# A change to a kernel

A Trainium2 kernel in raw Bass. Each change is traced through the code before it is run; then its result is given, and at the end why.

## The inputs

From the reference program:

~~~python
D_MODEL = 1024
BATCH = 1
SEQ = 512
DEPTH = 2
GRID_W = 64
CTX_LEN = 256
HEAD_DIM = 64
ATTN_HEADS = 8
KV_HEADS = 2
Q_PER_KV = ATTN_HEADS // KV_HEADS
ATTN_WIDTH = ATTN_HEADS * HEAD_DIM
KV_WIDTH = KV_HEADS * HEAD_DIM
WINDOW = 128
BLOCK = 128
FOURIER_GROUPS = 4
FOURIER_GROUP_DIM = 64
FOURIER_WIDTH = FOURIER_GROUPS * FOURIER_GROUP_DIM
CONV_GROUPS = 4
CONV_WIDTH = 256
CONV_TAPS = 3
MIX_WIDTH = ATTN_WIDTH + FOURIER_WIDTH + CONV_WIDTH
PROJ_SIZES = (ATTN_WIDTH, KV_WIDTH, KV_WIDTH, ATTN_WIDTH,
              FOURIER_WIDTH, FOURIER_WIDTH,
              CONV_WIDTH, CONV_WIDTH, CONV_WIDTH, CONV_WIDTH)
PROJ_WIDTH = 2 * ATTN_WIDTH + 2 * KV_WIDTH + 2 * FOURIER_WIDTH + 4 * CONV_WIDTH
ROPE_FREQS = HEAD_DIM // 4
ROPE_BASE = 10000.0
NORM_EPS = 1e-6
A_HEADS = 6
A_PAIRS = ((128, 1), (512, 4), (2048, 16))
B_HEADS = 4
B_QK_DIM = 32
B_V_DIM = 2 * B_QK_DIM
C_HEADS = 6
C_Q_LORA = 256
C_KV_LORA = 128
C_NOPE = 64
C_ROPE = 32
C_V = 64
ROPE_THETA = 10000.0
def setup_inputs(seed=0):
    out = dict(first_inputs(seed))
    for name, value in second_inputs(seed + 1).items():
        if name != "x":
            out[name + "_2"] = value
    return out
def setup_inputs(seed=0):
    import zlib
    import numpy as np
    out = dict(_drawn_inputs(seed))
    spreads = {}
    factors = {'b_mod': 2.918,
     'sink': 8.0,
     'conv_b': 8.0,
     'q_norm_g_2': 8.0,
     'kv_norm_g_2': 8.0,
     'diff_lambda_2': 7.142,
     'subln_g_2': 6.466}
    for name, (base, spread) in spreads.items():
        noise = np.random.default_rng([zlib.crc32(name.encode()), seed]).standard_normal(out[name].shape)
        drawn = base * np.exp(spread * noise) if base else spread * noise
        out[name] = __import__('jax').numpy.asarray(drawn.astype(out[name].dtype))
    for name, factor in factors.items():
        out[name] = (out[name] * factor).astype(out[name].dtype)
    return out
~~~

## The kernel

This version passes the check below. Parts that the changes do not touch are left out, as marked.

~~~python
from contextlib import ExitStack
import numpy as np
import concourse.bass as bass
from concourse import mybir
F32 = mybir.dt.float32
F32R = mybir.dt.float32r
ALU = mybir.AluOpType
ACT = mybir.ActivationFunctionType
AX_X = mybir.AxisListType.X
P = 128
D = 1024
KD = D // P
# ... lines 13 to 51 left out
def _rows(name, l, row, col, k, n, to=0, pitch=None):
# ... lines 53 to 110 left out
        for name, l, row, col, k, c, to, pitch in parts:
# ... lines 112 to 122 left out
        self.sem = ctx.enter_context(nc.semaphore(name))
        self.seen = seen.setdefault(name, {})
        self.count = 0
    def nth(self, key, by=1):
        self.count += by
        self.seen[key] = self.count
        return by
    def name_latest(self, key):
        self.seen[key] = self.count
    def at(self, key):
        return self.seen.get(key, 1)
# ... lines 134 to 206 left out
def _program(nc, I, out, seen):
    ctx = ExitStack()
    with ctx:
        base = -(-nc.sbuf_base // 64) * 64
        names = {}
        def at(name, shape, off, dt=F32):
            n = 4 * int(np.prod(shape[1:]))
            assert base + off + n <= nc.sbuf_usable_end, (name, off, n)
            names[name] = (off, n)
            return nc.alloc_sbuf_tensor_at(name, shape, dt, offset=base + off)
# ... lines 217 to 377 left out
        ps = ctx.enter_context(nc.psum_tensor("ps", [P, 8, 512], F32))
# ... lines 379 to 407 left out
        s_pt_b = Signal(nc, ctx, seen, "pt_b")
# ... lines 409 to 423 left out
        s_kr_all = Signal(nc, ctx, seen, "kr_all")
# ... lines 425 to 434 left out
        s_mixed = Signal(nc, ctx, seen, "mixed")
# ... lines 436 to 490 left out
        s_turned = Signal(nc, ctx, seen, "turned")
# ... lines 492 to 578 left out
        def units2():
            def unit(kind, h, i, q, k, v, mask, at_col):
                n, w = P * (i + 1), HD if kind == "b" else VW
                return dict(kind=kind, head=h, i=i, n=n, q=q[:, P * i:P * i + P], k=k[:, 0:n], vs=[v[:, j, w * h:w * h + w] for j in range(i + 1)],
                            mask=mask[:, 384 - P * i:SEQ], col=at_col + HD * h, second=False, first=False)
            pairs, others = [], []
            for h in range(B_HEADS):
                for i in SLOT_ORDER:
                    two = [unit("b", h, i, bq[:, 2 * h + m, :], bk[:, 2 * h + m, :], vb, strip(A_HEADS + h), 384) for m in range(2)]
                    two[0]["first"], two[1]["second"] = True, True
                    pairs.append(two)
            for h in range(C_HEADS):
                others += [unit("c", h, i, qc[0:QC, h, :], kc[0:QC, h, :], vc, strips_g[:, 0, :], 640) for i in SLOT_ORDER]
            for h in range(A_HEADS):
                others += [unit("a", h, i, qa[:, h, :], K_TWICE[h], va, strip(h), 0) for i in (SLOT_ORDER if h < A_HEADS - 1 else (3, 2, 1, 0))]
            u = [x for two in pairs[:EARLY // 2] for x in two]
            done = 0
            for n, two in enumerate(pairs[EARLY // 2:]):
                upto = (n + 1) * 34 // len(pairs[EARLY // 2:])
                u += two + others[done:upto]
                done = upto
            u += others[done:]
            ranks = []
            for i, x in enumerate(u):
                x["rank"] = None
                if not x["first"]:
                    x["rank"] = len(ranks)
                    ranks.append(i)
                x["sum"] = 4 * (dict(a=0, b=A_HEADS, c=A_HEADS + B_HEADS)[x["kind"]] + x["head"]) + x["i"]
            return u, ranks
        N_S, N_T, N_B = 3, 3, 5
        S_BANKS, T_BANKS, OUT_BANKS = (4, 6, 0), (2, 1, 3), (7, 5)
        UNITS, RANKS = units2()
        STEPS = len(UNITS) + N_B - 1
        FROM = N_B
        LOADS_FROM = EARLY + N_B + 1
        def probs_of(i):
            return strips[:, B_HEADS + EARLY_AT[i], :] if i < EARLY else sc2[(i - EARLY) % N_B]
        LAST = len(RANKS) - 1
        SCORED_LAST = {(u["kind"], u["head"]): i for i, u in enumerate(UNITS)}
        def turns(step):
            i = step - (N_B - 1)
            return UNITS[i]["rank"] if 0 <= i < len(UNITS) else None
        turn_step = {turns(step): step for step in range(STEPS)}
        last_of = {}
        for r, i in enumerate(RANKS):
            last_of[UNITS[i]["kind"], UNITS[i]["head"]] = r
        GROUPS, MIXED, group_of = [[]], {}, {}
        for r, i in enumerate(RANKS):
            if len(GROUPS) == 1 and len(GROUPS[0]) == XT or len([q for q in GROUPS[-1] if UNITS[RANKS[q]]["kind"] != "b"]) == XT:
                GROUPS.append([])
            GROUPS[-1].append(r)
            group_of[r] = len(GROUPS) - 1
        for g, ranks in enumerate(GROUPS):
            singles = 0
            for r in ranks:
                u = UNITS[RANKS[r]]
                if u["kind"] != "b":
                    a = VW * u["i"]
                elif g == 0:
                    a = HD * u["i"]
                else:
                    a, singles = VW * XT + HD * singles, singles + 1
                MIXED[r] = OUT_BANKS[g % 2], a
                assert a + VW <= 512
            heads = {(UNITS[RANKS[r]]["kind"], UNITS[RANKS[r]]["head"]) for r in ranks if g == 0 or UNITS[RANKS[r]]["kind"] != "b"}
            assert len(heads) == 1
        assert all(len(group) >= XT for group in GROUPS) and len(GROUPS) % 2 == 1 and GROUPS[-1][-1] == LAST
        def pt_place(y, r):
            u, landing = UNITS[RANKS[r]], raw_of((y, "up"))
            if u["kind"] == "b":
                where, a = ((pt_rows, 768), (landing, 1792), (pt_vc, 0), (landing, 1280))[u["i"]]
            elif group_of[r] % 2 == 0:
                where, a = landing, (1152, 896, 512, 0)[u["i"]]
            else:
                where, a = ((pt_rows, 640), (pt_rows, 384), (pt_rows, 0), (pt_cos, 0))[u["i"]]
            return where[:, a:a + u["n"]]
        def pt_free(r):
            u = UNITS[RANKS[r]]
            if u["kind"] == "b":
                before = [group_of[q] for q in range(r) if UNITS[RANKS[q]]["kind"] == "b" and UNITS[RANKS[q]]["i"] == u["i"]]
# ... lines 660 to 666 stand in the diff
        chunk_heads = {k: [("a", 2 * k), ("a", 2 * k + 1)] if k < 3 else [("b", 2 * (k - 3)), ("b", 2 * (k - 3) + 1)] if k < 5
                       else [("c", 2 * (k - 5)), ("c", 2 * (k - 5) + 1)] for k in range(KD)}
        turn_at = {}
        for k in (5, 6, 7, 0, 1, 2):
            e = max(out_step[w] for w in chunk_heads[k])
            if e + 4 < STEPS:
                turn_at[e + 2] = k
        REST = [k for k in (0, 1, 2, 3, 4) if k not in turn_at.values()]
        assert REST == [2, 3, 4]
        AB = (4, 6, 1, 3, 4, 6)
        BB = {"bq": (1, 3), "bk": (5, 7)}
        CB = {"kn": (6, 1, 3), "qn": (0, 4, 6)}
        VCB = (2, 1, 3, 5)
        ROTB = (5, 7)
        TURNED = {}
        for step in range(STEPS):
            if turns(step) is not None:
                TURNED["unit", turns(step)] = T_BANKS[len(TURNED) % N_T]
            if step in turn_at:
                TURNED["chunk", turn_at[step]] = T_BANKS[len(TURNED) % N_T]
        def bank_of(y, what, t):
            if what == "h":
                return 2 * (t % 2)
            return 2 * ((t + 2) % 4) if y == DEPTH else 2 * t
        CTX_BANKS = (4, 5, 0, 1)
        SIDES = (2, 3, 0, 1)
        EARLY1 = 4
        def score_at(i):
            return 1024 * (i % 2)
        def slots(y):
            return sc, pt, 1024, (2, 2, 2, 4)
        def turned_at(i):
            return (4 * 512, 6 * 512 - P)[i % 2]
        def mixed_at(i):
            return 7 * 512 + HD * (i % 2)
        assert PLAIN == SPLIT and all(split_at[(DEPTH + l, "down", 0)] == split_at[(DEPTH + l, "ff", 0)] + PLAIN for l in range(DEPTH))
        QUADS = {"A11": 0, "A12": 1, "A21": 2, "A22": 3}
        USED_BY = {"A11": "P1", "S2": "P6", "S3": "P7", "A12": "P2", "S4": "P3", "A22": "P4", "S1": "P5"}
        MAIN, EXT = ("A11", "S2", "S3", "A12"), ("S4", "A22", "S1")
        RB = ((4, 5, 2), (3, 6, 7))
        SUM_BANK = {"S1": 0, "S2": 1, "S4": 0, "S3": 1}
        def piece_of(y, j, name):
            i = split_at[(y, "ff", j % PLAIN)] % SPLIT
            if name in MAIN:
                a = PIECE * MAIN.index(name)
                return w_hi[:, i, a:a + PIECE], w_lo[:, i, a:a + PIECE]
            n = EXT.index(name)
            return ext_hi[:, j % 2, n, :], ext_lo[:, j % 2, n, :]
        def quad_of(y, j, name):
            a = PIECE * QUADS[name]
            return raw_of((y, "ff", j))[:, a:a + PIECE]
        def columns_of(block, t):
            return block[:, :, P * (t % 2):P * (t % 2) + P]
        def turned_block(g, t):
            return B[("G11", "G12", "G21", "G22")[2 * g + t // 2]]
        block = ctx.enter_context(nc.Block())
        @block.sync
        def _(sp):
            for half in range(2):
                t = 2 * half
                sp.dma_start(res[:, t:t + 2, :], I["x"][0, t * P:(t + 2) * P, :].rearrange("(t p) d -> p t d", p=P)).then_inc(s_x_landed[half].sem, 16)
            for n, (what, _) in enumerate(stream):
                if what == Q0:
                    sp.dma_start(raw_q0[:], I["tiles"][n, :, :]).then_inc(s_q0_landed.sem, 16)
                    continue
                if place[what] >= RAW:
                    before = ring[place[what] - RAW]
                    if before in FIRST:
                        sp.wait_ge(s_mm.sem, s_mm.at(("tile", before)))
                    elif before in WEIGHED:
                        sp.wait_ge(s_weigh.sem, s_weigh.at(before))
                    elif by_blocks(before):
                        sp.wait_ge(s_pool_piece.sem, s_pool_piece.at((before, "A22")))
                        sp.wait_ge(s_sum.sem, s_sum.at((before, "S3")))
                    else:
                        sp.wait_ge(s_tile_lo.sem, s_tile_lo.at(before))
                    if before[1] == "up":
                        sp.wait_ge(s_mixed.sem, s_mixed.at((before[0], len(GROUPS) - 1)))
                if what == WEIGHED[0]:
                    for dst, src in consts:
# ... lines 747 to 784 left out
        def _(pool):
# ... lines 786 to 846 left out
            for i, what in enumerate(splits):
# ... lines 848 to 866 left out
                if what[1:] == ("o", 0, 0):
# ... lines 868 to 870 left out
                    pool.tensor_tensor(kc[R, 0, :], qr[R, 1, :], tmp_c[R, 1, :], ALU.add).then_inc(s_kr_all.sem, s_kr_all.nth((what[0], 0)))
                    pool.wait_ge(s_kr_all.sem, s_kr_all.at((what[0], 0)))
                    for h in range(1, C_HEADS):
                        pool.tensor_copy(kc[R, h, :], kc[R, 0, :]).then_inc(s_kr_all.sem, s_kr_all.nth((what[0], h)))
                    pool.wait_ge(s_kr_all.sem, s_kr_all.at((what[0], C_HEADS - 1)))
# ... lines 876 to 892 left out
        def _(act):
# ... lines 894 to 997 left out
            def exp_units(y, units, at_step):
                s_, t_, width, (n_s, n_t, n_o, n_b) = slots(y)
                assert n_b == EARLY1
                for p in range(len(units) // 2):
                    if EARLY1 - 1 <= 2 * p + 2 < len(units):
                        exp1(y, units, 2 * p + 2)
                    for i in (2 * p, 2 * p + 1):
                        n, o0 = P * len(units[i]["vs"]), turned_at(i)
                        act.wait_ge(s_turned.sem, s_turned.at((y, i)))
                        if i >= 2:
                            act.wait_ge(s_mixed.sem, s_mixed.at((y, i - 2)))
# ... lines 1009 to 1277 left out
            for l in range(DEPTH):
# ... lines 1279 to 1336 left out
                def exp2(i):
                    u = UNITS[i]
                    p_ = probs_of(i)[:, 0:u["n"]]
                    act.wait_ge(s_scored.sem, s_scored.at((y, i)))
                    if u["kind"] == "b":
# ... lines 1342 to 1371 left out
                for step in range(FROM, STEPS):
                    r = turns(step)
                    if r is not None:
                        if not copied_by_vector(r):
                            act.wait_ge(s_turned.sem, s_turned.at((y, r)))
                            if pt_free(r) is not None:
                                act.wait_ge(s_mixed.sem, s_mixed.at((y, pt_free(r))))
                            act.activation(pt_place(y, r), ps[:, TURNED["unit", r], 0:UNITS[RANKS[r]]["n"]], ACT.Copy).then_inc(s_pt.sem, s_pt.nth((y, r)))
                    if step == FROM:
                        exp2(EARLY + 1)
                    if EARLY + 2 <= step < len(UNITS):
# ... lines 1383 to 1389 left out
                    if step - 1 in turn_at:
                        k = turn_at[step - 1]
                        act.wait_ge(s_aot.sem, s_aot.at((y, k)))
                        act.activation(g_hi[:, CHUNKS.index(k), :], ps[:, TURNED["chunk", k], :], ACT.Copy).then_inc(s_hi.sem, s_hi.nth((y, "m", k)))
                root((y, "sub"), 0, 16)
                split_next()
                act.wait_ge(s_mixed.sem, s_mixed.at((y, len(GROUPS) - 1)))
# ... lines 1397 to 1468 left out
        def _(pe):
# ... lines 1470 to 1529 left out
            def attend(y, units):
                s_, t_, width, (n_s, n_t, n_o, n_b) = slots(y)
                pairs = len(units) // 2
                for p in range(pairs + 1):
                    if p > 0:
# ... lines 1535 to 1545 left out
                        m.then_inc(s_mixed.sem, s_mixed.nth((y, two[0])))
                        s_mixed.name_latest((y, two[1]))
                    if p < pairs:
# ... lines 1549 to 1559 left out
                        m.then_inc(s_turned.sem, s_turned.nth((y, two[0])))
                        s_turned.name_latest((y, two[1]))
# ... lines 1562 to 1879 left out
            for l in range(DEPTH):
# ... lines 1881 to 1942 left out
                def score(i):
                    u, b = UNITS[i], S_BANKS[i % N_S]
                    pe.wait_ge(*emptied[b])
                    emptied[b] = s_scored.after((y, i))
                    if u["kind"] == "c":
                        pe.wait_ge(s_roped.sem, s_roped.at((y, 1)))
                        pe.wait_ge(s_kr_all.sem, s_kr_all.at((y, u["head"])))
                        pe.wait_ge(s_proj.sem, s_proj.at((y, "qn", 2, 1)))
                    if u["kind"] == "a":
# ... lines 1952 to 2015 left out
                def turn_chunk(k, b):
# ... lines 2017 to 2020 left out
                    else:
                        pe.wait_ge(s_o_out.sem, s_o_out.at((y, max(group_of[last_of[w]] for w in chunk_heads[k]))))
# ... lines 2023 to 2025 left out
                def mix(g):
                    kinds = {UNITS[RANKS[r]]["kind"] for r in GROUPS[g]}
# ... lines 2028 to 2034 left out
                    for r in GROUPS[g]:
                        u, (b, a), turned = UNITS[RANKS[r]], MIXED[r], pt_place(y, r)
                        if copied_by_vector(r):
                            pe.wait_ge(s_pt_b.sem, s_pt_b.at((y, r)))
# ... lines 2039 to 2044 left out
                    m.then_inc(s_mixed.sem, s_mixed.nth((y, g)))
                for i in range(EARLY + 2, EARLY + N_S):
                    score(i)
                for step in range(FROM, STEPS):
                    if EARLY + N_S <= step < len(UNITS):
                        score(step)
                    r = turns(step)
                    if r is not None:
                        i, b = RANKS[r], TURNED["unit", r]
                        if UNITS[i]["second"]:
# ... lines 2055 to 2058 left out
                        emptied[b] = s_pt_b.after((y, r)) if copied_by_vector(r) else s_pt.after((y, r))
                        for j in range(len(UNITS[i]["vs"])):
                            m = pe.transpose(ps[:, b, P * j:P * j + P], probs_of(i)[:, P * j:P * j + P], ident[:])
                        m.then_inc(s_turned.sem, s_turned.nth((y, r)))
                        if r - 2 in (group[-1] for group in GROUPS):
                            mix(group_of[r - 2])
                    if step in turn_at:
                        turn_chunk(turn_at[step], TURNED["chunk", turn_at[step]])
# ... lines 2067 to 2100 left out
                def half_rows(j, half, turned=None):
# ... lines 2102 to 2108 left out
                    for c, key in enumerate(("gate", "ffup")):
# ... lines 2110 to 2114 left out
                        if c == 0 and turned is not None:
# ... lines 2116 to 2197 left out
        def _(dve):
# ... lines 2199 to 2208 left out
            def attend(y, units, first):
# ... lines 2210 to 2221 left out
                def rows_out(i):
                    o0 = mixed_at(i)
                    dve.wait_ge(s_mixed.sem, s_mixed.at((y, i)))
# ... lines 2225 to 2230 left out
                for p in range(len(units) // 2):
                    for i in (2 * p + EARLY1, 2 * p + EARLY1 + 1):
                        if i < len(units):
                            dve.wait_ge(s_turned.sem, s_turned.at((y, i - n_b)))
# ... lines 2235 to 2551 left out
            for l in range(DEPTH):
# ... lines 2553 to 2593 left out
                def scored(i):
                    u = UNITS[i]
# ... lines 2596 to 2599 left out
                def pair(i):
                    u = UNITS[i]
# ... lines 2602 to 2604 left out
                    step(V.tensor_scalar(ratio, ratio, sums[:, u["sum"]:u["sum"] + 1], lam[:, 4:5], ALU.mult, ALU.mult))
                    V.scalar_tensor_tensor(probs_of(i)[:, 0:n], probs_of(i)[:, 0:n], ratio, probs_of(i - 1)[:, 0:n],
                                           ALU.mult, ALU.add).then_inc(s_paired.sem, s_paired.nth((y, i)))
                dve.wait_ge(s_strips_b.sem, s_strips_b.at(y))
                for i in range(4):
                    scored(i)
                dve.wait_ge(s_lam_exp.sem, s_lam_exp.at(y))
                step(V.scalar_tensor_tensor(lam[:, 4:5], lam[:, 3:4], lam[:, 2:3], lam_c[:, 0:1], ALU.subtract, ALU.add))
                for i in range(4, EARLY):
                    if i > 4:
                        dve.wait_ge(s_paired.sem, s_paired.at((y, (1, 3, 5)[i - 5])))
                    scored(i)
                    pair(2 * (i - 4) + 1)
                R = slice(HD, QC)
                for g, n in ((0, P), (1, QC)):
                    dve.wait_ge(s_rot.sem, s_rot.at((y, g)))
                    step(V.tensor_tensor(tmp_c[0:n, g, :], ps[0:n, ROTB[g], :], sin2[0:n, :], ALU.mult))
                    V.tensor_tensor(qr[0:n, g, :], qr[0:n, g, :], cos2[0:n, :], ALU.mult).then_inc(s_kr_parts.sem, s_kr_parts.nth(y))
                    dve.wait_ge(s_kr_parts.sem, s_kr_parts.count)
                    for h in range(4 * g, 4 if g == 0 else C_HEADS):
                        own = slice(32 * (h % 4), 32 * (h % 4) + 32)
                        V.tensor_tensor(qc[R, h, :], qr[own, g, :], tmp_c[own, g, :], ALU.add).then_inc(s_roped.sem, s_roped.nth((y, g)))
                def sub_norm(st):
                    o = ao[:, :, 384:640].rearrange("p t (h d) -> p t h d", d=HD)
                    sq = sq_b[:].rearrange("p (t h) d -> p t h d", t=XT)
                    if st == B_DONE + 1:
                        dve.wait_ge(s_o_out.sem, s_o_out.at((y, max(group_of[last_of["b", h]] for h in range(B_HEADS)))))
                        step(V.tensor_tensor(sq, o, o, ALU.mult))
                    if st == B_DONE + 2:
                        step(V.tensor_reduce(ssq[:, 0:16], sq_b[:], AX_X, ALU.add))
                        V.tensor_scalar(ssq[:, 0:16], ssq[:, 0:16], 1.0 / HD, 1e-5, ALU.mult, ALU.add).then_inc(s_var.sem, s_var.nth((y, "sub")))
                    if st == STEPS:
                        inverse((y, "sub"), 0, 16)
                        step(V.tensor_scalar(rstd[:, 0:16], rstd[:, 0:16], lam_c[:, 1:2], None, ALU.mult))
                        r = rstd[:, 0:16].rearrange("p (t h) -> p t h", t=XT).unsqueeze(3).broadcast_to((P, XT, B_HEADS, HD))
                        step(V.tensor_tensor(o, o, r, ALU.mult))
                        g = subln[:].unsqueeze(1).unsqueeze(1).broadcast_to((P, XT, B_HEADS, HD))
                        V.tensor_tensor(o, o, g, ALU.mult).then_inc(s_sub.sem, s_sub.nth(y))
                def rows_out2(r):
                    g = group_of[r]
                    if r != GROUPS[g][-1]:
                        return
                    b = OUT_BANKS[g % 2]
                    singles = [] if g == 0 else [q for q in GROUPS[g] if UNITS[RANKS[q]]["kind"] == "b"]
                    u = [UNITS[RANKS[q]] for q in GROUPS[g] if q not in singles][0]
                    w = HD if g == 0 else VW
                    rows = ps[:, b, 0:XT * w].rearrange("p (i d) -> p i d", d=w)
                    s0 = u["sum"] - u["i"]
                    totals = recips[:, s0:s0 + XT].unsqueeze(2)
                    if g == 0:
                        step(V.reciprocal(totals, sums[:, s0:s0 + XT].unsqueeze(2)))
                    for q in singles:
                        x = UNITS[RANKS[q]]
                        V.reciprocal(recips[:, x["sum"]:x["sum"] + 1], sums[:, x["sum"]:x["sum"] + 1]).then_inc(s_b_recip.sem, s_b_recip.nth((y, q)))
                    dve.wait_ge(s_mixed.sem, s_mixed.at((y, g)))
                    if g > 0:
                        step(V.reciprocal(totals, rows[:, :, HD:VW]))
                    m = V.tensor_tensor(ao[:, :, u["col"]:u["col"] + HD], rows[:, :, 0:HD], totals.broadcast_to((P, XT, HD)), ALU.mult)
                    for q in singles:
                        m.then_inc(s_rows_part.sem, s_rows_part.nth((y, q)))
                        x = UNITS[RANKS[q]]
                        dve.wait_ge(s_b_recip.sem, s_b_recip.at((y, q)))
                        m = V.tensor_scalar(ao[:, x["i"], x["col"]:x["col"] + HD], ps[:, b, MIXED[q][1]:MIXED[q][1] + HD],
                                            recips[:, x["sum"]:x["sum"] + 1], None, ALU.mult)
                    m.then_inc(s_o_out.sem, s_o_out.nth((y, g)))
                for st in range(EARLY, STEPS):
                    if st - 2 == EARLY + 1:
                        pair(st - 2)
                    if turns(st) is not None and turns(st) >= 3:
                        rows_out2(turns(st) - 3)
                    if EARLY + 1 < st - 2 < len(UNITS) and UNITS[st - 2]["second"]:
                        pair(st - 2)
                    if st < len(UNITS):
                        u = UNITS[st]
                        if st >= EARLY + N_B and UNITS[st - N_B]["first"]:
                            dve.wait_ge(s_paired.sem, s_paired.at((y, st - N_B + 1)))
                        elif st >= EARLY + N_B:
                            dve.wait_ge(s_turned.sem, s_turned.at((y, UNITS[st - N_B]["rank"])))
                        if u["kind"] == "c":
                            dve.wait_ge(s_causal.sem, s_causal.at(y))
# ... lines 2685 to 2690 stand in the diff
                        dve.wait_ge(s_kr_all.sem, s_kr_all.at((y, C_HEADS - 1)))
                        lo_part(g_lo[:, CHUNKS.index(k), :], ps[:, TURNED["chunk", k], :], g_hi[:, CHUNKS.index(k), :], (y, "m", k), (y, "m", k))
                assert B_DONE + 2 < STEPS
                for r in range(LAST - 2, LAST + 1):
                    rows_out2(r)
                sub_norm(STEPS)
                for n, k in enumerate(REST):
                    lo_part(g_lo[:, CHUNKS.index(k), :], ps[:, n % 4, :], g_hi[:, CHUNKS.index(k), :], (y, "m", k), (y, "m", k))
                def residual(n, ch, t, key, bank, counted=True):
                    dve.wait_ge(s_mm.sem, s_mm.at(key))
                    x_ = res[:, t, 512 * ch:512 * ch + 512]
                    V.scalar_tensor_tensor(x_, x_, ALPHA, ps[:, bank, :], ALU.mult, ALU.add).then_inc(s_resid.sem, s_resid.nth((y, n, ch, t)))
                    if counted:
                        dve.wait_ge(s_resid.sem, s_resid.at((y, n, ch, t)))
                        step(V.bn_stats(bn[:, t, ch, :], x_))
                def statistics(n, t):
                    step(V.bn_aggr(mean_var[:, t, :], bn[:, t, :, :].rearrange("p c s -> p (c s)")))
                    V.tensor_scalar(ssq[:, t:t + 1], mean_var[:, t, 1:2], LN_EPS, None, ALU.add).then_inc(s_var.sem, s_var.nth((y, n, t)))
                def norm(n, w, done, t):
                    dve.wait_ge(s_ln.sem, s_ln.at((y, n)))
                    if (n, l) == (2, DEPTH - 1) and t < XT - 1:
                        dve.wait_ge(s_root.sem, s_root.at((y, n, t)))
                        step(V.scalar_tensor_tensor(res[:, t, :], res[:, t, :], centre[:, t, 1:2], w[:, 0, :], ALU.add, ALU.mult))
                    else:
                        step(V.scalar_tensor_tensor(res[:, t, :], res[:, t, :], mean_var[:, t, 0:1], w[:, 0, :], ALU.subtract, ALU.mult))
                    inverse((y, n, t), t, 1)
                    if (n, l, t) == (2, DEPTH - 1, XT - 1):
                        for half in range(2):
                            c = slice(512 * half, 512 * half + 512)
                            V.scalar_tensor_tensor(res[:, t, c], res[:, t, c], rstd[:, t:t + 1], w[:, 1, c], ALU.mult,
                                                   ALU.add).then_inc(done.sem, done.nth((y, t, half)))
                    else:
                        V.scalar_tensor_tensor(res[:, t, :], res[:, t, :], rstd[:, t:t + 1], w[:, 1, :], ALU.mult,
                                               ALU.add).then_inc(done.sem, done.nth((y, t)))
                for t in range(XT):
                    residual(1, 0, t, (y, "o", 0, t), 4 + t)
                def block_lo_rows(t):
                    for g in range(2):
                        hi, lo = turned_block(g, t)
                        lo_part(columns_of(lo, t), ps[:, bank_of(y, "h", t) + g, :].rearrange("p (c n) -> p c n", c=4),
                                columns_of(hi, t), (y, "h", t, g), (y, "h", t, g))
                def block_sums(t):
                    b = bank_of(y, "h", t)
                    g12, g22 = (ps[:, b + g, :].rearrange("p (c n) -> p c n", c=4) for g in range(2))
                    f = {name: columns_of(f32_of[name], t) for name in f32_of}
                    if t == 2:
                        dve.wait_ge(s_block_f.sem, s_block_f.at((y, 1, 1)))
                    V.tensor_tensor(f["T1"], g12, f["G11"], ALU.subtract).then_inc(s_sum.sem, s_sum.nth((y, t, "T1")))
                    dve.wait_ge(s_sum.sem, s_sum.at((y, t, "T1")))
                    V.tensor_tensor(f["T2"], g22, f["T1"], ALU.subtract).then_inc(s_sum.sem, s_sum.nth((y, t, "T2")))
                    dve.wait_ge(s_sum.sem, s_sum.at((y, t, "T2")))
                    V.tensor_tensor(f["T3"], f["T2"], f["G11"], ALU.subtract).then_inc(s_sum.sem, s_sum.nth((y, t, "T3")))
                    V.tensor_tensor(f["T4"], f["G21"], f["T2"], ALU.subtract).then_inc(s_sum.sem, s_sum.nth((y, t, "T4")))
                def block_lo(name):
                    dve.wait_ge(s_block_hi.sem, s_block_hi.at((y, name)))
                    V.tensor_tensor(B[name][1][:], f32_of[name][:], B[name][0][:].bitcast(F32), ALU.subtract).then_inc(s_block_lo.sem, s_block_lo.nth((y, name)))
                def first_sums(j):
                    what = (y, "ff", j)
                    wait_landed(dve, what)
                    if j > PLAIN:
                        dve.wait_ge(s_piece_lo.sem, s_piece_lo.at(((y, "ff", j - 1), "S3")))
                    V.tensor_tensor(ps[:, SUM_BANK["S1"], :], quad_of(y, j, "A21"), quad_of(y, j, "A22"), ALU.add).then_inc(s_sum.sem, s_sum.nth((what, "S1")))
                    dve.wait_ge(s_sum.sem, s_sum.at((what, "S1")))
                    V.tensor_tensor(ps[:, SUM_BANK["S2"], :], ps[:, SUM_BANK["S1"], :], quad_of(y, j, "A11"), ALU.subtract).then_inc(s_sum.sem, s_sum.nth((what, "S2")))
                def last_sums(j):
                    what = (y, "ff", j)
                    dve.wait_ge(s_piece_lo.sem, s_piece_lo.at((what, "S2")))
                    V.tensor_tensor(ps[:, SUM_BANK["S4"], :], quad_of(y, j, "A12"), ps[:, SUM_BANK["S2"], :], ALU.subtract).then_inc(s_sum.sem, s_sum.nth((what, "S4")))
                    dve.wait_ge(s_sum.sem, s_sum.at((what, "S4")))
                    V.tensor_tensor(ps[:, SUM_BANK["S3"], :], quad_of(y, j, "A11"), quad_of(y, j, "A21"), ALU.subtract).then_inc(s_sum.sem, s_sum.nth((what, "S3")))
                def piece_lo(j, name):
                    what, (hi, lo) = (y, "ff", j), piece_of(y, j, name)
                    dve.wait_ge(s_piece_hi.sem, s_piece_hi.at((what, name)))
                    V.tensor_tensor(lo, ps[:, SUM_BANK[name], :], hi.bitcast(F32), ALU.subtract).then_inc(s_piece_lo.sem, s_piece_lo.nth((what, name)))
                def joined(j, name, to, product, bank, other):
                    dve.wait_ge(s_product.sem, s_product.at((y, j, product)))
                    V.tensor_tensor(to, ps[:, bank, 0:QUARTER], other, ALU.add).then_inc(s_joined.sem, s_joined.nth((y, j, name)))
                def second_sum(j):
                    dve.wait_ge(s_first_f.sem, s_first_f.at((y, j)))
                    joined(j, "U2", hid[:, j, 0:QUARTER], "P6", RB[j % 2][1], first_f[:, j % 2, :])
# ... lines 2771 to 2874 left out
def kernel(**inputs):
# ... lines 2876 to 2885 left out
    for _ in range(2):
        nc = bacc.Bacc("TRN2", target_bir_lowering=False, num_devices=1)
        aps = {n[3:]: nc.dram_tensor(n, a.shape, F32, kind="ExternalInput").ap() for n, a in arrays.items()}
        y = nc.dram_tensor("y", (1, SEQ, D), F32, kind="ExternalOutput").ap()
        _program(nc, aps, y, seen)
    return run_bass_kernel_spmd(nc, [arrays], core_ids=[0]).results[0]["y"]
~~~

## The check

Each version is built for the chip and then run in the instruction-level simulator with its race detector on. The run must end, and the outputs must be finite and agree with the reference within bounds. A version can fail by a data race, a semaphore race, a deadlock, NaN or inf, wrong values, a read of memory that it has not written, or a refusal by the build. The simulator fills memory that was never written with NaN and refuses most reads of bytes that still belong to an earlier tile.

## Change 1, to the kernel above

~~~diff
--- before.py
+++ after.py
@@ -660,7 +660,7 @@
                 return before[-1] if before else None
             return group_of[r] - 2 if group_of[r] > 2 else None
         def copied_by_vector(r):
-            return False
+            return UNITS[RANKS[r]]["kind"] == "b"
         ended = {what: GROUPS[group_of[r]][-1] for what, r in last_of.items()}
         out_step = {what: turn_step[r + 3] if r + 3 <= LAST else STEPS for what, r in ended.items()}
         B_DONE = max(out_step["b", h] for h in range(B_HEADS))
@@ -2685,6 +2685,14 @@
                         if u["kind"] == "a":
                             dve.wait_ge(s_strips.sem, s_strips.at(y))
                         scored(st)
+                    r = turns(st)
+                    if r is not None and copied_by_vector(r):
+                        dve.wait_ge(s_turned.sem, s_turned.at((y, r)))
+                        if r == 0:
+                            dve.wait_ge(s_kr_all.sem, s_kr_all.at((y, 0)))
+                        if pt_free(r) is not None:
+                            dve.wait_ge(s_mixed.sem, s_mixed.at((y, pt_free(r))))
+                        V.tensor_copy(pt_place(y, r), ps[:, TURNED["unit", r], 0:UNITS[RANKS[r]]["n"]]).then_inc(s_pt_b.sem, s_pt_b.nth((y, r)))
                     sub_norm(st)
                     if st - 2 in turn_at:
                         k = turn_at[st - 2]
~~~

### Trace

1. Hunks.
 - Hunk 1: `copied_by_vector(r)` goes from `False` to `kind == "b"`. It steers ACT's copy loop, PE's `emptied[b]` and PE's wait in `mix`; semaphores `s_pt` and `s_pt_b`.
 - Hunk 2: the DVE step loop gains, after `scored(st)` and before `sub_norm(st)`, a copy of PSUM bank `TURNED["unit", r]` (one of 2, 1, 3) into `pt_place(y, r)`. Its waits are `s_turned`, `s_kr_all` for r = 0, and `s_mixed` at `pt_free(r)`; it increments `s_pt_b`.

2. Operand legality. `V.tensor_copy` has one PSUM input and an SBUF output. The Trainium skill's PSUM page lets VectorE read PSUM and allows one tensor input from it, so this is legal. Widths are at most 512 fp32, one bank.

3. Constants. In the DVE code, `for i in range(4, EARLY)` does `pair(2 * (i - 4) + 1)` and indexes `(1, 3, 5)[i - 5]`, so i is at most 7. The step loop resumes with `pair(EARLY + 1)`. All earlier pairs must be covered: EARLY - 4 = EARLY / 2, so EARLY = 8, giving pairs 1, 3, 5, 7, then 9. Also N_B = 5, FROM = 5.

4. Ranks by hand. Units 0..7 are four b pairs of head 0. A `first` unit has no rank, so units 1, 3, 5, 7 are ranks 0, 1, 2, 3. `turns(step)` uses i = step - 4: rank 0 at step 5, rank 1 at step 7, rank 2 at step 9, rank 3 at step 11. `GROUPS[0]` closes at length XT = 4: ranks 0..3.

5. Does every b rank get exactly one copier? ACT loops `for step in range(FROM, STEPS)`, from 5, and now skips each b rank through `if not copied_by_vector(r)`. PE loops from 5 as well. The DVE block sits in `for st in range(EARLY, STEPS)`, from 8. At st = 8, i = 4 is a `first`, so r is None. At st = 9, r = 2. Steps 5 and 7 are never visited by DVE, so ranks 0 and 1 are copied by nobody, and the `if r == 0` wait is dead code. The printed DVE stretch before the loop contains no such copy; lines 2553 to 2593 and the short bodies of `scored` and `pair` are left out.

6. Do the waits for ranks 0 and 1 hang? PE waits `s_pt_b.at((y, 0))`. No `nth` ever sets that key, and `at` is `self.seen.get(key, 1)`, so the value is 1 in both builds. The first real increment comes from rank 2 at st = 9, making the count 1; rank 3 makes it 2. `after` is left out; if it resolves through `at`, rank 3's transpose into bank 2 (after rank 0) also waits for 1. Rank 2 uses bank 3, which neither rank 0 nor rank 1 holds, so DVE can copy it. Thus 1 is reached, rank 3 turns, and `mix(0)` sees 1, 1, 1, 2. Nothing hangs there.

7. What does `mix(0)` then read? For ranks 0 and 1, `turned = pt_place(y, r)` names two of the four b places in `pt_rows`, `landing` and `pt_vc`. This layer has put no transposed probabilities there. `landing` is a slot of the raw weight ring, which loads have filled before. What `pt_rows` and `pt_vc` last held stands in lines left out. The product for two of the four row blocks of b head 0 is therefore taken from stale bytes, and `rows_out2` carries it through `ao` into `sub_norm` and the output projection.

8. The remaining b ranks. Can DVE block on `s_mixed` at `pt_free(r)`? Take r = l + 1, where l ends group g - 1: PE issues that mix after turning l + 2, one or two steps later. The scores needed there go back to `scored(st - 2)` or `scored(st - 1)`, and the pair needed was made by DVE no later than step st, before the copy. PE proceeds, so there is no cycle. The next b unit with the same i waits for the earlier group's mix, which orders the overwrite after the read.

9. PSUM reuse. The turn after a copied b rank waits `s_pt_b.after`, incremented by the copy itself, so the bank is read before it is overwritten. Bank 2 after rank 0 has no reader at all, so no conflict arises there.

10. Weighing. The missing copies of ranks 0 and 1 are certain on every schedule, and the default value 1 lets the waits pass. Stale, most likely finite bytes enter the attention of b head 0, so wrong values are forecast. Less likely is a read of bytes never written, if `pt_rows` or `pt_vc` was untouched before, or a hang, if `after` treats a missing key otherwise.

Verdict before the run: it gives wrong values (chance of passing: 4 in 100).

### Result

The version read memory that it had not written, or went out of bounds.

~~~text
RuntimeError: Attempt to read data for sbuf tensor pt_rows_150 (id: 107) accessed memory that's potentially conflicting with
  - g_hi_118 (line 216, 
~~~

## Trying a fix

Step 5 of the trace found this: the vector loop starts at `EARLY` = 8, so ranks 0 and 1 have no copier. Likely `mix(0)` then reads `pt_rows` bytes still owned by `g_hi`; the message is cut after line 216. Both copies must be supplied before rank 2's.

~~~diff
--- before.py
+++ after.py
@@ -2686,6 +2686,7 @@
                             dve.wait_ge(s_strips.sem, s_strips.at(y))
                         scored(st)
-                    r = turns(st)
-                    if r is not None and copied_by_vector(r):
+                    for r in [turns(s) for s in (range(FROM, EARLY + 1) if st == EARLY else (st,))]:
+                        if r is None or not copied_by_vector(r):
+                            continue
                         dve.wait_ge(s_turned.sem, s_turned.at((y, r)))
                         if r == 0:
~~~

At st = 8 the vector engine now copies ranks 0 and 1, so `s_pt_b` counts 0, 1, 2, 3 in order and `mix(0)` reads written places. Their transposes need only pairs 1 and 3, made before the loop, and the `s_kr_all` wait is one that PE passes before its first turn. The risk is a hidden reader of the `pt_place` bytes that ACT's program order used to protect, or a left-out bank dependency; both look less likely than a pass. Chance of passing: 77 in 100.

The patched version passed the check.

The run confirms that copying ranks 0 and 1 at st = 8 cures the fault, and the check showed no second one; the patched version was not run on a chip. The whole change is kept. Banks 2 and 1 stay held until then; copies before the loop would be another place. "Before rank 2's" is no requirement, and in the first layer the copies of ranks 0 to 3 bring `s_pt_b` to 1, 2, 3 and 4. "Only pairs 1 and 3" guesses at left-out lines.

## Why change 1 failed

The rule that decides the case is the check's: the simulator refuses most reads of bytes that still belong to an earlier tile. A wait on a key that nothing sets falls back to the count 1 of `at`, which rank 2's copy supplies in the first layer; that wait stands for no write to the places of ranks 0 and 1.

Before the change ACT copied every rank from its loop over `range(FROM, STEPS)`, so each place was written again before `mix` read it. A chip would be harmed (not run): the matmul would consume leftover bytes and give wrong attention rows.

The trace in hindsight. Steps 4, 5 and 6 hold on recount, and the passing run of the patched version, which only adds the copies that step 5 missed, bears step 5 out: the real cause was reached.

The miss is in steps 7 and 10. Step 7 found that `mix(0)` reads places with none of this layer's transposed probabilities in them, then assumed the stale bytes would simply be read. Step 10 therefore ranked wrong values first and kept a refused read for bytes never written at all.

The check states the other case, bytes that still belong to an earlier tile. Buffers here are placed by hand, `nc.alloc_sbuf_tensor_at(name, shape, dt, offset=base + off)`, so separately named tensors can share bytes, and a skipped write leaves the earlier name as owner. Taken together with step 7's own finding, that made a refused read at least as likely as wrong values, although the lines that place the buffers are not printed.

To carry over. When a copy is moved to another engine, compare the first trip of both loops with the steps of every item the predicate now hands over. Where a write goes missing into hand-placed SBUF whose bytes still belong to another tensor, expect this simulator to refuse most reads of them before values are compared.
